# A change to a kernel

A Trainium2 kernel in raw Bass. Each change is traced through the code before it is run; then its result is given, and at the end why.

## The inputs

From the reference program:

~~~python
D_MODEL = 2048
BATCH = 1
SEQ = 256
DEPTH = 1
D_CONV = D_MODEL // 2
CONV_GROUPS = 16
CONV_WIDTH = 3
D_ATTN = D_MODEL - D_CONV
N_HEADS = 8
HEAD_DIM = D_ATTN // N_HEADS
D_MIX = D_CONV + D_ATTN
D_IN = 4 * D_CONV + 4 * D_ATTN
MOBA_BLOCK = 256
MOBA_TOPK = 3
Q_CHUNK = 64
EPS = 1e-6
CONV_WIDTH_2 = D_MODEL // 2
CONV_KERNEL = 31
SSM_WIDTH = D_MODEL // 2
SSM_GROUP = 16
SSM_GROUPS = SSM_WIDTH // SSM_GROUP
SSM_STATE = 64
N_BRANCHES = 2
IN_WIDTH = 2 * CONV_WIDTH_2 + SSM_WIDTH + N_BRANCHES * D_MODEL
PEER_HEADS = 8
PEER_KEYS = 128
PEER_EXPERTS = PEER_KEYS * PEER_KEYS
PEER_QDIM = 256
PEER_HALF = PEER_QDIM // 2
PEER_TOPK = 16
PEER_TOKEN_BLOCK = 128
RMS_EPS = 1e-6
LN_EPS = 1e-5
DT_MIN = 1e-3
DT_MAX = 1e-1
_drawn_inputs = setup_inputs
def setup_inputs(seed=0):
    out = dict(first_inputs(seed))
    for name, value in second_inputs(seed + 1).items():
        if name != "x":
            out[name + "_2"] = value
    return out
def setup_inputs(seed=0):
    import zlib
    import numpy as np
    out = dict(_drawn_inputs(seed))
    spreads = {}
    factors = {'norm_mix_2': 3.772,
     'b_gate_2': 26.162,
     'conv_b_dw_2': 13.373,
     'conv_ln_g_2': 13.105,
     'conv_ln_b_2': 24.348,
     'ssm_a_re_2': 64.0,
     'ssm_a_im_2': 19.653,
     'ssm_log_dt_2': 20.602,
     'ssm_b_re_2': 31.662,
     'ssm_b_im_2': 31.44,
     'ssm_c_re_2': 32.6,
     'ssm_c_im_2': 30.749,
     'norm_final_2': 20.167,
     'norm_ffn_2': 13.841}
    for name, (base, spread) in spreads.items():
        noise = np.random.default_rng([zlib.crc32(name.encode()), seed]).standard_normal(out[name].shape)
        drawn = base * np.exp(spread * noise) if base else spread * noise
        out[name] = __import__('jax').numpy.asarray(drawn.astype(out[name].dtype))
    for name, factor in factors.items():
        out[name] = (out[name] * factor).astype(out[name].dtype)
    return out
~~~

## The kernel

This version passes the check below. Parts that the changes do not touch are left out, as marked.

~~~python
from contextlib import ExitStack, contextmanager
import concourse.bass as bass
import concourse.mybir as mybir
F32 = mybir.dt.float32
F32R = mybir.dt.float32r
I32 = mybir.dt.int32
U32 = mybir.dt.uint32
BF16 = mybir.dt.bfloat16
ALU = mybir.AluOpType
ACT = mybir.ActivationFunctionType
AX_X = mybir.AxisListType.X
P = 128
T = 256
TT = T // P
D = 2048
KD = D // P
HALF = D // 2
KH = HALF // P
HEADS = 8
HEAD_DIM = P
EPS = 1e-6
LN_EPS = 1e-5
GROUPS, STATE, GCH = 64, 64, 16
PAIRS = GROUPS // 2
HPAIRS = PAIRS // 2
CHUNK = 16
CHUNKS = T // CHUNK
TAPS2 = 31
PEER_H, PEER_K, KEYS = 8, 16, 128
# ... lines 30 to 32 left out
PICKS = PEER_H * PEER_K
KU = 8
UG = D - KU * P
CV = 1024
VG = D - CV
CBANKS = CV // 512
PRELOADED = (2, 3, 4)
QUERY_RING = [t for t in range(16) if t not in PRELOADED]
RING = 3
U_AT = len(QUERY_RING)
PAIR_SLABS = KEYS // 2
V_AT = U_AT + PAIR_SLABS
QUARTERS, QKEYS = 4, KEYS // 4
CLAIM = PAIR_SLABS // QUARTERS
# ... lines 47 to 58 stand in the diff
U_USES = [ROW[:TT * PICKS].count(b) for b in range(ROWS)]
GROUP = 4
GROUPS_T = P // GROUP
CHUNK_T = 8
AHEAD, HELD = 6, 6
DRAIN_SLABS = 3
# ... lines 65 to 115 left out
C_GATE, C_CB, C_LNG, C_LNB, C_SKIP = 128, 160, 168, 176, 184
C_FINAL = 192
# ... lines 118 to 124 left out
class Chain:
    def __init__(self, eng, sem):
        self.eng, self.sem, self.n, self.base = eng, sem, 0, 0
# ... lines 128 to 130 left out
    def wait(self, but=0):
        self.eng.wait_ge(self.sem, self.base + (self.n - but))
    def do(self, ins):
        self.step(ins)
        self.wait()
    @contextmanager
    def loop(self, start, end, steps):
        before = self.n
# ... lines 139 to 143 left out
def build(nc, d):
    ctx = ExitStack()
    with ctx:
        def sb(name, shape, dt=F32):
            return ctx.enter_context(nc.sbuf_tensor(name, shape, dt))
        def sem(name):
            return ctx.enter_context(nc.semaphore(name))
# ... lines 151 to 167 left out
        ps = ctx.enter_context(nc.psum_tensor("ps", [P, 8, 512], F32))
# ... lines 169 to 191 left out
        eps_c, ln_eps_c = small[:, 0:1], small[:, 1:2]
        att_nmax, att_max, att_sum, att_rsum = small[:, 2:4], small[:, 4:6], small[:, 6:8], small[:, 8:10]
        out_parts, out_ss, out_sd, out_rs = small[:, 54:58], small[:, 10:12], small[:, 12:14], small[:, 14:16]
# ... lines 195 to 197 left out
        out_cols = small[:, 16:24].rearrange("p (t c) -> p t c", t=TT)
# ... lines 199 to 206 left out
        y_tok = norm_ws[:, 0:TT * VG].rearrange("p (a b) -> p a b", a=TT)
# ... lines 208 to 224 left out
        second_half = x_f[:, 3584:3840].bitcast(BF16)[:, 0:TT * PICKS]
# ... lines 226 to 238 left out
        gain_diag, gain_b = pairs_f[:, 4096:6144], pairs_f[:, 6144:8192]
        y_out = pairs_f[:, 8192:12288].rearrange("p (t n) -> p t n", t=TT)
        out_junk = pairs_f[:, 12288:16384]
        rows = [work[:, 2048 + 1024 * n:3072 + 1024 * n] for n in range(BASE_ROWS)] \
# ... lines 243 to 247 left out
        ps_v = ps[:, 0:TT * CBANKS, :].rearrange("p (t c) n -> p t c n", t=TT)
# ... lines 249 to 289 left out
        spread_abs, hot_ready = sem("spread_abs"), sem("hot_ready")
        chosen, chosen_summed = sem("chosen"), sem("chosen_summed")
        whole_turned, dots_ready, gelu_ready, w_ready, w_turned = (
            sem(n) for n in ("whole_turned", "dots_ready", "gelu_ready", "w_ready", "w_turned"))
        pair_ready, pair_done, pair_copied = sem("pair_ready"), sem("pair_done"), sem("pair_copied")
        gathered = [sem(f"gathered{n}") for n in range(ROWS)]
        row_free = [sem(f"row_free{n}") for n in range(ROWS)]
# ... lines 297 to 302 stand in the diff
        M_TOK, M_S = [M_B + 4, M_B + 5], []
        TOKENS = [(t, g) for t in range(TT) for g in range(KU // 4, 4)]
        def tokens_after(n):
            return (2, 3) if n == 3 else ()
        for n in range(16):
            for u in tokens_after(n):
                M_TOK.append(M_B + 4 + len(M_TOK) + len(M_S))
# ... lines 310 to 313 left out
        def _(sp):
            for g in range(4):
                sp.dma_start(x_t[:, 4 * g:4 * g + 4, :], d["x"][:, 4 * g:4 * g + 4, :]).then_inc(x_in[g], 16)
            w_in, w_out, w_in2, w_val, w_gate, w_cv, w_out2, w_q = (d[n] for n in (
                "w_in", "w_out", "w_in_2", "ssm_w_val_2", "ssm_w_gate_2", "conv_w_out_2", "w_out_2", "peer_w_q_2"))
            def load(w, slab, last_tile):
                at = len(slab_ends)
                if at >= NSLAB:
                    sp.wait_ge(proj_done, slab_ends[at - NSLAB])
                sp.dma_start(w_raw[:, at % NSLAB, :], w[slab]).then_inc(raw_landed[at % NSLAB], 16)
                slab_ends.append(last_tile)
            slab_ends = []
            for t in range(32):
                if t == NSLAB:
                    sp.dma_start(b_nat, d["ssm_b"]).then_inc(b_in, 16)
                load(w_in, 4 * KH + t, TILE_IN + t + 1)
            for part in (0, 2, 1, 3):
                for t in range(KH):
                    load(w_in, part * KH + t, TILE_IN + len(slab_ends) + 1)
            for t in range(16):
                load(w_out, t, TILE_OUT + t + 1)
                if t == 8:
                    sp.wait_ge(y_final, 1 + KH)
                    sp.dma_start(ct, d["ssm_c"]).then_inc(c_in, 16)
# ... lines 338 to 348 left out
            sp.wait_ge(merged, KD)
            sp.dma_start(subt, d["peer_sub_keys_2"]).then_inc(subk_in, 16)
            for t in range(4, 16):
                load(w_out2, t, TILE_OUT2 + t + 1)
                if t in (8, 10, 12):
                    n = (t - 8) // 2
                    sp.dma_start(w_q_early[n], w_q[PRELOADED[n]]).then_inc(q_landed[n], 16)
            def load_tail(n, src):
                sp.dma_start(w_raw[:, n % RING, :], src).then_inc(tail_landed[n % RING], 16)
            for n, t in enumerate(QUERY_RING):
                sp.wait_ge(proj_done, TILE_OUT2 + 13 + n if n < RING else TILE_WQ + QUERY_RING[n - RING] + 1)
                load_tail(n, w_q[t])
                if n == RING - 1:
                    sp.wait_ge(proj_freed, freed(TILE_OUT2 + 16))
                    sp.dma_start(d["x_kept"], x_f).then_inc(x_kept, 16)
            for s in range(PAIR_SLABS):
                if s < RING:
                    sp.wait_ge(proj_done, TILE_WQ + QUERY_RING[U_AT + s - RING] + 1)
                else:
                    sp.wait_ge(u_done, s - RING + 1)
                load_tail(U_AT + s, d["peer_u_dense"][s])
                if s in (24, 40):
                    t = (24, 40).index(s)
                    sp.wait_ge(second_ready, t + 1)
                    sp.dma_start(d["second_kept"][t], second_half[:, t * PICKS:(t + 1) * PICKS]).then_inc(second_kept, 16)
            for s in range(PAIR_SLABS):
                if s < RING:
                    sp.wait_ge(u_done, PAIR_SLABS + s - RING + 1)
                else:
                    sp.wait_ge(v_done, s - RING + 1)
                load_tail(V_AT + s, d["peer_v_dense"][s])
# ... lines 380 to 390 stand in the diff
            nc.gpsimd.memset(ident[:, :], 0.0).then_inc(consts_set, 1)
            nc.gpsimd.memset(ones[:, :], 1.0).then_inc(consts_ready, 1)
            pool.wait_ge(consts_set, 1)
            nc.gpsimd.affine_select(out=ident[:, :], in_=ident[:, :], compare_op=ALU.not_equal, fill=1.0, base=0,
                                    pattern=[[-1, P]], channel_multiplier=1).then_inc(consts_ready, 1)
            nc.gpsimd.memset(mask, 0.0).then_inc(mask_set, 1)
# ... lines 397 to 413 left out
            part_of = {first * PEER_K: n + 1 for n, (first, last) in enumerate(HEAD_PARTS)} \
                | {PICKS + first * PEER_K: len(HEAD_PARTS) + n + 1 for n, (first, last) in enumerate(LATE_PARTS)}
            for g in range(TT * PICKS):
                if g in part_of:
                    pool.wait_ge(picks_ready, part_of[g])
                b = ROW[g]
                if USES[g] > 0:
                    pool.wait_ge(row_free[b], USES[g])
                elif b < BASE_ROWS:
# ... lines 423 to 426 left out
            for g in range(TT * PICKS):
                s = TT * PICKS + g
                b = ROW[s]
                if USES[s] > 0:
                    pool.wait_ge(row_free[b], USES[s])
                if g < len(LATE_ORDER):
                    if b >= BASE_ROWS:
                        pool.wait_ge(u_done, PAIR_SLABS)
                    elif b in (2, 3):
                        pool.wait_ge(chosen, TT * GROUPS_T)
                    elif b in (4, 5):
# ... lines 438 to 442 left out
        def _(pe):
# ... lines 444 to 504 left out
            def out_product(t, order, ready):
# ... lines 506 to 509 left out
                for k in order:
                    pe.wait_ge(y_final, ready(k))
                    src = HC0 + k if k < KH else Q0 + k - KH
                    mm = nc.tensor.matmul(ps_p[:, t % PSLOTS, :], w[:, k, :], slot(src), start=(k == order[0]), stop=(k == order[-1]))
                mm.then_inc(proj_done, 1)
            def wide_pair(i, early, ready, place):
# ... lines 516 to 521 left out
                for first, last in ((0, early), (early, KD)):
                    for j, (t, high, low, out) in enumerate(parts):
# ... lines 524 to 526 left out
                        for k in range(first, last):
# ... lines 528 to 541 left out
            def sum_square(n, count, q0, r):
# ... lines 543 to 545 left out
                nc.tensor.matmul(ps_n[:, 0:T], ones[:, :], sq[:, n % SQ, :], start=(n == 0),
                                 stop=(n == count - 1), skip_group_check=True).then_inc(sq_summed, 1)
# ... lines 548 to 553 left out
            for n in [*range(0, 8, 2), *range(8, KD)]:
                if n < 8:
                    pe.wait_ge(x_paired, n // 2 + 1)
                elif n < 12:
# ... lines 558 to 595 left out
            for t in range(8):
                wide_product(split_in(56 + t))
                for n in range(4):
                    if t < 2:
                        sum_square(4 * t + n, KH, 16, 10)
                    elif t in (4, 5):
# ... lines 602 to 717 left out
            def first_head(t, n):
                cols = slice(t * P, (t + 1) * P)
# ... lines 720 to 733 left out
            def turn_keys(t):
# ... lines 735 to 737 left out
                cols = slice(t * PICKS, (t + 1) * PICKS)
                nc.tensor.transpose(ps_keys[:, 0:P], first_key[:, cols], ident[:, :])
                nc.tensor.transpose(ps_keys[:, P:2 * P], second_key[:, cols], ident[:, :]).then_inc(keys_turned, 1)
# ... lines 741 to 765 left out
            def turn_weights(t):
                pe.wait_ge(w_ready, t + 1)
                nc.tensor.transpose(ps_turn[:, 2 * P + t * P:2 * P + (t + 1) * P], pick_w[:, t * PICKS:(t + 1) * PICKS], ident[:, :]).then_inc(w_turned, 1)
# ... lines 769 to 851 left out
            for t in range(TT):
# ... lines 853 to 857 left out
                mm.then_inc(block_done, 1)
        @block.scalar
        def _(act):
# ... lines 861 to 871 left out
            def split_minus_high(n):
# ... lines 873 to 876 left out
                nc.scalar.activation(w_high[:, i % NHIGH, :], w_raw[:, s % NSLAB, :], ACT.Copy, scale=-1.0).then_inc(minus_high, 1)
# ... lines 878 to 880 left out
            def square(n, q0, src):
                if q0 + n >= SQ:
                    act.wait_ge(sq_summed, q0 if n < SQ else q0 + n - SQ + 1)
                nc.scalar.activation(sq[:, n % SQ, :], src, ACT.Square).then_inc(squared, 1)
            def root(r, q_end, width, eps=eps_c, summed=sq_summed):
# ... lines 886 to 888 left out
                nc.scalar.activation(sdev[:, 0:T], ps_n[:, 0:T], ACT.Sqrt, bias=eps, scale=1.0 / width).then_inc(rooted, 1)
# ... lines 890 to 896 left out
            for n in range(12):
# ... lines 898 to 901 left out
                nc.scalar.activation(sq[:, n % SQ, :], x_t[:, n, :], ACT.Square).then_inc(squared, 1 if n < 11 else 5)
# ... lines 903 to 914 left out
            def head_inputs(head):
                act.wait_ge(sq_summed, KD)
                nc.scalar.activation(sq[:, 0, :], slot(head + Q0), ACT.Square).then_inc(head_squared, 1)
                nc.scalar.activation(sq[:, 1, :], slot(head + K0), ACT.Square).then_inc(head_squared, 1)
                act_copy(att_v, slot(head + V0)).then_inc(v_copied, 1)
            def one_head(head):
                act.wait_ge(head_summed, head + 1)
                act.wait_ge(rstd_ready, head + 1)
                nc.scalar.activation(sdev, ps_n, ACT.Sqrt, bias=eps_c, scale=1.0 / HEAD_DIM).then_inc(rooted, 1)
# ... lines 924 to 928 left out
                for j, (lo, hi) in enumerate(((0, P), (P, 3 * P))):
                    act.wait_ge(nmax_ready, head + 1)
                    nc.scalar.activation(att_p[:, lo:hi], att_s[:, lo:hi], ACT.Exp, bias=att_nmax[:, j:j + 1],
                                         scale=HEAD_DIM ** -0.5, accum_out=att_sum[:, j:j + 1]).then_inc(exp_ready, 1)
# ... lines 933 to 973 left out
            for k in range(KD):
# ... lines 975 to 979 left out
                src, dst = (Q0 + k, KH + k) if k < KH else (HC0 + k - KH, k - KH)
                act_copy(o_high[:, dst, :], slot(src)).then_inc(o_high_ready, 1)
                if k == 2:
                    conv_gate(7)
            def out_squares(tile0, split0, q0, c0, gained_at, beside=None):
                for n in range(KD):
# ... lines 986 to 991 left out
                    nc.scalar.activation(gained_at(n), x_t[:, n, :], ACT.Copy, scale=params[:, c0 + n:c0 + n + 1]).then_inc(gained, 1)
                    if beside is not None:
                        beside(n)
            def ssm_matrices(n):
# ... lines 996 to 1000 left out
                elif n == 12:
                    act.wait_ge(c_in, 16)
                    c_im = ct[:, 1].rearrange("p a b -> p (a b)")
                    nc.scalar.activation(c_im, c_im, ACT.Copy, scale=-1.0).then_inc(c_signed, 1)
            out_squares(TILE_OUT, SPLIT_OUT, 32, C_MIX, lambda n: gained_in[:, n, :], ssm_matrices)
            root(12, 1, D, summed=acc_summed)
# ... lines 1007 to 1014 left out
            def skip_matrix(a):
                nc.scalar.activation(skip_diag[:, a % 4, :], ident[:, :], ACT.Copy, scale=params[:, C_SKIP + a:C_SKIP + a + 1]).then_inc(skip_ready, 1)
# ... lines 1017 to 1025 left out
            for t, (kind, n) in enumerate(BRANCH):
# ... lines 1027 to 1030 left out
                if t > 0:
                    read_out(TILE_IN2, t, slot(BRANCH_SLOT[kind] + n), ACT.Sigmoid if kind == "sig" else ACT.Copy)
                if t in (SPLIT_AT - 3, SPLIT_AT - 2):
                    split_high(SPLIT_BRANCH + t - SPLIT_AT + 3)
                elif t in (SPLIT_AT, SPLIT_AT + 1):
# ... lines 1036 to 1046 left out
            for t in range(32):
                dst = slot(GA0 + t) if t < KD else slot(gb(t - KD))
                read_out(TILE_GATE, t, dst, ACT.Sigmoid, bias=params[:, C_GATE + t:C_GATE + t + 1])
# ... lines 1050 to 1053 left out
                elif t == SSM_OUT + 1:
                    for a in range(4):
                        ssm_gelu(a)
                elif t == LN_MEAN:
                    act.wait_ge(centred, 1)
                    nc.scalar.activation(sdev[:, 0:T], ps_n[:, 0:T], ACT.Copy, scale=1.0 / HALF).then_inc(rooted, 1)
                elif t == LN_SQUARE:
                    act.wait_ge(centred, 2)
                    for k in range(KH):
                        nc.scalar.activation(slot(LNSQ0 + k), slot(CONV0 + k), ACT.Square).then_inc(squared, 1)
                elif t == LN_VAR:
                    root(14, 56, HALF, ln_eps_c)
                elif t == LN_OUT:
                    for k in range(KH):
                        act.wait_ge(ln_scaled, k + 1)
                        nc.scalar.activation(slot(CONV0 + k), slot(CONV0 + k), ACT.Silu,
                                             bias=params[:, C_LNB + k:C_LNB + k + 1]).then_inc(conv_act, 1)
            for t in range(16):
# ... lines 1072 to 1074 left out
                elif t < 8:
                    skip_matrix(t)
                elif t in (11, 13):
# ... lines 1078 to 1085 left out
            for t in range(32):
# ... lines 1087 to 1089 left out
                read_out(TILE_VG, t, slot(val(u) + m), ACT.Copy if m < 2 else ACT.Sigmoid)
# ... lines 1091 to 1101 left out
            nc.scalar.activation(token_sd, ps_n[:, 0:16], ACT.Sqrt, bias=eps_c, scale=1.0 / D).then_inc(rooted, 1)
            def token_scaled(dst, src, t):
                return nc.scalar.activation(dst, src, ACT.Copy, scale=token_rs[:, t:t + 1])
# ... lines 1105 to 1136 left out
            def softmax_exp(t):
                cols = slice(t * PICKS, (t + 1) * PICKS)
                act.wait_ge(best_ready, t + 1)
                nc.scalar.activation(gates[:, cols], gates[:, cols], ACT.Exp).then_inc(best_exp, 1)
            def keys_out(t):
                cols = slice(t * PICKS, (t + 1) * PICKS)
                act.wait_ge(keys_turned, t + 1)
                act_copy(first_t[:, cols], ps_keys[:, 0:P])
                act_copy(second_t[:, cols], ps_keys[:, P:2 * P]).then_inc(keys_copied, 1)
            def spread_second(c):
                src = d["second_kept"].rearrange("t p n -> (t p n)")[c * CHUNK_T * P:(c + 1) * CHUNK_T * P]
                act.dma_start(spread[:, c % 2, :], src.unsqueeze(0).broadcast_to([P, CHUNK_T * P])).then_inc(spread_in[c % 2], 16)
            def second_compared(c):
# ... lines 1150 to 1153 left out
                nc.scalar.activation(hot, spread[:, c % 2, :], ACT.Abs, bias=minus_key).then_inc(spread_abs, 1)
# ... lines 1155 to 1157 left out
                nc.scalar.activation(hot, hot, ACT.Relu, bias=one_c, scale=-1.0).then_inc(hot_ready, 1)
# ... lines 1159 to 1162 left out
            def dots_gelu(t):
                cols = slice(t * PICKS, (t + 1) * PICKS)
                act.wait_ge(dots_ready, t + 1)
                nc.scalar.activation(pick_w[:, cols], dots[:, cols], ACT.Gelu_apprx_tanh).then_inc(gelu_ready, 1)
            act.wait_ge(iota_ready, 3)
            for s in range(PAIR_SLABS):
                if s == 20:
                    softmax_exp(0)
                elif s == 28:
                    keys_out(0)
                elif s == 2 * CLAIM:
                    for b in range(BASE_ROWS, BASE_ROWS + EARLY_ROWS):
                        act.wait_ge(row_free[b], U_USES[b])
                elif s == 44:
                    softmax_exp(1)
                elif s == 45:
                    keys_out(1)
                elif s == 3 * CLAIM:
# ... lines 1181 to 1183 left out
                elif s == PAIR_SLABS - 2:
                    for b in (2, 3):
                        act.wait_ge(row_free[b], U_USES[b])
# ... lines 1187 to 1206 left out
            act.wait_ge(v_done, CLAIM + 1)
            for k in range(KD):
                nc.scalar.activation(gain_diag[:, k * P:(k + 1) * P], ident[:, :], ACT.Copy,
                                     scale=params[:, C_FINAL + k:C_FINAL + k + 1]).then_inc(gain_turned, 1)
            for c in range(4):
                act.wait_ge(gain_spread, c + 1)
# ... lines 1213 to 1229 stand in the diff
            v = nc.vector
            v.memset(eps_c, EPS).then_inc(eps_ready, 1)
            v.memset(ln_eps_c, LN_EPS).then_inc(eps_ready, 1)
            v.memset(ps_p, 0.0).then_inc(proj_freed, PSLOTS)
            v.memset(ps_o, 0.0).then_inc(out_ready, 1)
            def gain_input(g):
# ... lines 1236 to 1264 left out
            def invert_root(r):
                dve.wait_ge(rooted, r)
                v.reciprocal(rstd[:, 0:T], sdev[:, 0:T]).then_inc(rstd_ready, 1)
# ... lines 1268 to 1284 left out
            def scal(out, in0, s1, s2, op0, op1):
                own.do(v.tensor_scalar(out, in0, s1, s2, op0, op1))
            def stt(out, in0, s, in1, op0, op1):
                own.do(v.scalar_tensor_tensor(out=out, in0=in0, scalar=s, in1=in1, op0=op0, op1=op1))
            def tt(out, a, b, op):
                own.do(v.tensor_tensor(out, a, b, op))
# ... lines 1291 to 1361 left out
            own.do(v.reciprocal(t1, t0))
# ... lines 1363 to 1378 left out
            while n < CHUNK:
# ... lines 1380 to 1382 left out
                for c, (p, q, op) in enumerate(((by_re, by_im, ALU.subtract), (by_im, by_re, ALU.add))):
                    own.step(v.tensor_tensor(s0, re, p, ALU.mult))
                    own.do(v.tensor_tensor(s1, im, q, ALU.mult))
                    own.do(v.tensor_tensor(powers[:, c, n:2 * n, :], s0, s1, op))
# ... lines 1387 to 1391 left out
            own.do(v.memset(b_diag, 0.0))
# ... lines 1393 to 1395 left out
            for c, (p, q, op) in enumerate(((f_re, f_im, ALU.subtract), (f_im, f_re, ALU.add))):
                input_tile(LAM_AFTER + 4 + c)
                own.step(v.tensor_tensor(pw3, b_nat[:, 0, :, :], p, ALU.mult))
                own.do(v.tensor_tensor(pw4, b_nat[:, 1, :, :], q, ALU.mult))
                for s in range(2):
                    half = slice(s * STATE, (s + 1) * STATE)
# ... lines 1402 to 1406 left out
            def conv_tap(tap):
                lag = 2 - tap
                for n in range(KH):
# ... lines 1410 to 1413 left out
                    else:
                        ins = v.scalar_tensor_tensor(out=y[:, lag:T], in0=u[:, 0:T - lag], scalar=w, in1=y[:, lag:T],
# ... lines 1416 to 1419 left out
            for head in range(HEADS):
                input_tile(24 + 4 * head + 1)
                dve.wait_ge(rooted, head + 2)
                v.reciprocal(rstd, sdev).then_inc(rstd_ready, 1)
# ... lines 1424 to 1432 left out
                own.do(v.tensor_tensor(att_s, ps_s, mask, ALU.add))
                own.step(v.tensor_reduce(att_max[:, 0:1], att_s[:, 0:P], AX_X, ALU.max))
                own.do(v.tensor_reduce(att_max[:, 1:2], att_s[:, P:3 * P], AX_X, ALU.max))
# ... lines 1436 to 1438 left out
                own.do(v.reciprocal(att_rsum, att_sum))
# ... lines 1440 to 1443 left out
                if head == HEADS - 2:
                    dve.wait_ge(proj_freed, freed(BG0))
                    own.do(v.tensor_tensor(slot(CG0, KH), slot(CG0, KH), slot(HC0, KH), ALU.mult))
# ... lines 1447 to 1480 left out
            for k in range(KD):
                src, dst = (Q0 + k, KH + k) if k < KH else (HC0 + k - KH, k - KH)
                dve.wait_ge(o_high_ready, KD + k + 1)
                v.tensor_tensor(o_low[:, dst, :], slot(src), o_high[:, dst, :], ALU.subtract).then_inc(o_low_ready, 1)
# ... lines 1485 to 1506 left out
            def operand_low(count, src, dst):
                dve.wait_ge(o_high_ready, count)
                v.tensor_tensor(o_low[:, dst, :], src, o_high[:, dst, :], ALU.subtract).then_inc(o_low_ready, 1)
# ... lines 1510 to 1513 left out
            def scan(half):
                dve.wait_ge(bu_freed, 16 * (half + 1))
                pairs = slice(HPAIRS * half, HPAIRS * half + HPAIRS)
                def rotate(here, source, j, width):
                    by_re, by_im = (prod[n][:, 0:2 * HPAIRS * width].rearrange("p (c r k) -> p c r k", c=2, r=HPAIRS) for n in range(2))
                    part = lambda c: source[:, c].unsqueeze(1).broadcast_to([P, 2, HPAIRS, width])
                    power = lambda table: table[:, :, j, pairs].unsqueeze(3).broadcast_to([P, 2, HPAIRS, width])
                    own.wait()
                    own.step(v.tensor_tensor(by_re, part(0), power(powers), ALU.mult))
                    own.step(v.tensor_tensor(by_im, part(1), power(crossed), ALU.mult))
# ... lines 1524 to 1531 left out
                last = xs[:, CHUNK - 1]
                for k in range(1, CHUNKS):
                    rotate(last[:, :, :, k:k + 1], last[:, :, :, k - 1:k], CHUNK - 1, 1)
                for j in range(CHUNK - 1):
                    rotate(xs[:, j, :, :, 1:CHUNKS], last[:, :, :, 0:CHUNKS - 1], j, CHUNKS - 1)
# ... lines 1537 to 1541 left out
            def conv(first, count, low, lags, base=SPLIT_GATE):
                for n in range(first, first + count):
                    dve.wait_ge(proj_freed, freed(TILE_IN2 + BRANCH.index(("sig", n)) + 1))
                    own.step(v.tensor_tensor(slot(GLU0 + n), slot(GLU0 + n), slot(SIG0 + n), ALU.mult))
                for lag in range(TAPS2):
                    for n in range(first, first + count):
                        own.wait(count - 1)
# ... lines 1549 to 1558 left out
            def centre():
                dve.wait_ge(rooted, 13)
                acc = slots[:, CONV0:CONV0 + KH, :]
                own.do(v.tensor_tensor(acc, acc, sdev[:, 0:T].unsqueeze(1).broadcast_to([P, KH, T]), ALU.subtract))
                v.tensor_copy(small[:, 46:47], small[:, 0:1]).then_inc(centred, 1)
                v.tensor_copy(small[:, 47:48], small[:, 0:1]).then_inc(rstd_ready, 1)
            def scale_conv():
                dve.wait_ge(rooted, 14)
                v.reciprocal(ln_rstd, sdev[:, 0:T]).then_inc(rstd_ready, 1)
# ... lines 1568 to 1576 left out
            def beside_scan(j):
                if j == 5:
                    centre()
                elif j == 10:
                    scale_conv()
                elif j in LOW_STEPS:
                    split_low(SPLIT_GATE + 19 + LOW_STEPS.index(j))
            def gate_values(u):
                dve.wait_ge(proj_freed, freed(TILE_VG + 4 * u + 4))
                own.do(v.tensor_tensor(slot(val(u), 2), slot(val(u), 2), slot(val(u) + 2, 2), ALU.mult))
# ... lines 1587 to 1626 left out
            v.reciprocal(token_rs, token_sd.rearrange("p (t c) -> p t c", t=TT)[:, :, 0]).then_inc(rstd_ready, 1)
            s4 = tk_s.rearrange("p (h c k) -> p h c k", h=PEER_H, c=2)
            def best16(src, val, idx):
                n = range(len(src))
                for half in range(2):
                    at = slice(8 * half, 8 * half + 8)
                    for m in n:
                        own.step(v.max(val[m][:, at], src[m]))
                    own.wait()
                    for m in n:
                        own.step(v.max_index(idx[m][:, at], val[m][:, at], src[m]))
                    if half == 0:
                        for m in n:
                            own.step(v.match_replace(src[m], val[m][:, at], src[m], -3.0e38))
                    own.wait()
            def head_picks(t, h):
# ... lines 1643 to 1651 left out
                own.do(v.tensor_tensor(tk_cand.rearrange("p (a b) -> p a b", a=16),
# ... lines 1653 to 1655 left out
            def experts(t, first, last):
                own.wait()
                dve.wait_ge(iota_ready, 1)
                n, at = (last - first) * PEER_K, slice(first * PEER_K, last * PEER_K)
                keys = slice(first * 2 * PEER_K, last * 2 * PEER_K)
                own.step(v.tensor_scalar(tk_hi[:, at], tk_pos[:, at], 4, None, ALU.logical_shift_right))
                own.step(v.tensor_scalar(tk_lo[:, at], tk_pos[:, at], 15, None, ALU.bitwise_and))
                own.do(v.tensor_copy(tk_if[:, keys], tk_iu[:, keys]))
                own.step(v.tensor_copy(tk_hif[:, at], tk_hi[:, at]))
                own.do(v.tensor_copy(tk_lof[:, at], tk_lo[:, at]))
                i4 = tk_if[:, keys].rearrange("p (h c k) -> p h c k", h=last - first, c=2)
                hot = onehot[:, 0:n * 16].rearrange("p (n a) -> p n a", a=16)
                hot4 = onehot[:, 0:n * 16].rearrange("p (h k a) -> p h k a", h=last - first, k=PEER_K)
                e1, e2 = (key[:, t * PICKS + first * PEER_K:t * PICKS + last * PEER_K] for key in (first_key, second_key))
                for c, (pos, e) in enumerate(((tk_hif, e1), (tk_lof, e2))):
                    own.do(v.tensor_tensor(hot, pos[:, at].unsqueeze(2).broadcast_to([P, n, 16]),
                                           iota16.unsqueeze(1).broadcast_to([P, n, 16]), ALU.is_equal))
                    own.do(v.tensor_tensor(hot4, hot4, i4[:, :, c, :].unsqueeze(2).broadcast_to([P, last - first, PEER_K, 16]), ALU.mult))
                    own.do(v.tensor_reduce(e, hot, AX_X, ALU.add))
                ids = picks[:, t * P + first * PEER_K:t * P + last * PEER_K]
                ins = v.scalar_tensor_tensor(out=ids, in0=e1, scalar=float(KEYS), in1=e2, op0=ALU.mult, op1=ALU.add)
                ins.then_inc(picks_ready, 1)
            def less_best(t):
                cols = slice(t * PICKS, (t + 1) * PICKS)
                own.wait()
                v.tensor_copy(second_half[:, cols], second_key[:, cols]).then_inc(second_ready, 1)
                g = gates[:, cols].rearrange("p (h k) -> p h k", h=PEER_H)
                best = tk_best.rearrange("p (h k) -> p h k", h=PEER_H)
                v.tensor_tensor(g, best, best[:, :, 0:1].broadcast_to([P, PEER_H, PEER_K]), ALU.subtract).then_inc(best_ready, 1)
            def softmax(t):
                g = gates[:, t * PICKS:(t + 1) * PICKS].rearrange("p (h k) -> p h k", h=PEER_H)
                dve.wait_ge(best_exp, t + 1)
                own.do(v.tensor_reduce(head_sum, g, AX_X, ALU.add))
                own.do(v.reciprocal(head_rs, head_sum))
                own.do(v.tensor_tensor(g, g, head_rs.unsqueeze(2).broadcast_to([P, PEER_H, PEER_K]), ALU.mult))
            def dot_row(g):
                b = ROW[g]
                dve.wait_ge(gathered[b], 16 * (USES[g] + 1))
                v.scalar_tensor_tensor(out=rows[b], in0=rows[b], scalar=1.0, in1=h_tok[:, g // PICKS, :], op0=ALU.mult,
                                       op1=ALU.mult, accum_out=dots[:, g:g + 1]).then_inc(row_free[b], 1)
            def choose(g):
                dve.wait_ge(chosen, g + 1)
                for a in range(GROUP):
                    tok = GROUP * g + a
                    picked = ps[:, g % 4, a * P:(a + 1) * P]
                    ins = v.scalar_tensor_tensor(out=picked, in0=iota_key, scalar=first_t[:, tok:tok + 1], in1=picked, op0=ALU.is_equal,
                                                 op1=ALU.mult, accum_out=whole_t[:, tok:tok + 1])
                ins.then_inc(chosen_summed, 1)
            def sum_dots(t):
                cols = slice(t * PICKS, (t + 1) * PICKS)
                dve.wait_ge(whole_turned, t + 1)
                v.scalar_tensor_tensor(out=dots[:, cols], in0=ps_turn[:, t * P:(t + 1) * P], scalar=token_rs[:, t:t + 1], in1=dots[:, cols],
                                       op0=ALU.mult, op1=ALU.add).then_inc(dots_ready, 1)
            def weigh(t):
                cols = slice(t * PICKS, (t + 1) * PICKS)
                dve.wait_ge(gelu_ready, t + 1)
                v.tensor_tensor(pick_w[:, cols], pick_w[:, cols], gates[:, cols], ALU.mult).then_inc(w_ready, 1)
            def weights_out(t):
                dve.wait_ge(w_turned, t + 1)
                own.do(v.tensor_copy(weight_t[:, t * P:(t + 1) * P], ps_turn[:, 2 * P + t * P:2 * P + (t + 1) * P]))
# ... lines 1716 to 1723 left out
            def add_row(g):
                s = TT * PICKS + g
                b, t = ROW[s], g // PICKS
                dve.wait_ge(gathered[b], 16 * (USES[s] + 1))
                if g % PICKS == 0:
                    v.tensor_scalar(y_tok[:, t, :], rows[b], pick_w[:, g:g + 1], None, ALU.mult).then_inc(row_free[b], 1)
                else:
                    v.scalar_tensor_tensor(out=y_tok[:, t, :], in0=rows[b], scalar=pick_w[:, g:g + 1], in1=y_tok[:, t, :],
                                           op0=ALU.mult, op1=ALU.add).then_inc(row_free[b], 1)
                dve.wait_ge(row_free[b], USES[s] + 1)
# ... lines 1734 to 1750 stand in the diff
            head_picks(0, 0)
            experts(0, 0, 1)
            dve.wait_ge(misc_freed, M_TOK[1] + 1)
            row_dots(0, 7)
            head_picks(0, 1)
            experts(0, 1, 2)
            row_dots(7, 19)
            head_picks(0, 2)
            experts(0, 2, 3)
            row_dots(19, 31)
# ... lines 1761 to 1763 left out
            row_dots(31, 44)
# ... lines 1765 to 1768 left out
            for h in range(8):
                row_dots(44 + 8 * h, 52 + 8 * h)
# ... lines 1771 to 1773 left out
                if h == 3:
                    experts(1, 0, 4)
            experts(1, 4, 8)
            less_best(1)
            dve.wait_ge(misc_freed, M_TOK[3] + 1)
            row_dots(108, 160)
# ... lines 1780 to 1791 stand in the diff
            weigh(0)
            for g in range(GROUPS_T + 3, GROUPS_T + AHEAD - 1):
                choose(g)
            weights_out(0)
            choose(GROUPS_T + AHEAD - 1)
            for g in range(GROUPS_T):
                if g == GROUPS_T - HELD + 1:
                    sum_dots(1)
                elif g == GROUPS_T - 3:
                    weigh(1)
                elif g == GROUPS_T - 1:
                    weights_out(1)
                place(g)
                if g > 0 and g - 1 + AHEAD < GROUPS_T:
                    choose(GROUPS_T + g - 1 + AHEAD)
            for g in range(GROUPS_T, TT * GROUPS_T):
# ... lines 1808 to 1820 stand in the diff
    kts = w.shape[0] // P
    n = SLAB // kts
    return w.reshape(kts, P, w.shape[1] // n, n).transpose(2, 1, 0, 3).reshape(-1, P, SLAB)
def table_parts(u, v):
    u_dense = u[:, 0:KU * P].reshape(PAIR_SLABS, 2, P, KU, P).transpose(0, 4, 1, 3, 2).reshape(PAIR_SLABS, P, 2 * KU * P)
    v_dense = v[:, 0:CV].reshape(PAIR_SLABS, 2, P, CV).transpose(0, 2, 1, 3).reshape(PAIR_SLABS, P, 2 * CV)
    return {"peer_u_dense": u_dense, "peer_v_dense": v_dense, "peer_u_rows": u[:, KU * P:], "peer_v_rows": v[:, CV:]}
def by_partition(a):
    return a.reshape(-1, P).T
def turned(inputs, np):
# ... lines 1831 to 1844 left out
    for n, name in enumerate(("ssm_c_re_2", "ssm_c_im_2")):
        part = inputs[name][0].reshape(KH, KH, GCH, STATE)
        for g in range(KH):
            c[STATE * (g % 2):STATE * (g % 2) + STATE, n, :, GCH * g:GCH * g + GCH] = part[:, g].transpose(2, 0, 1)
    return {"x": inputs["x"][0].T.reshape(KD, P, T).transpose(1, 0, 2), "params": params, "ssm_rates": rates, "ssm_b": b, "ssm_c": c,
            "peer_sub_keys_2": inputs["peer_sub_keys_2"][0].transpose(3, 0, 1, 2).reshape(P, 16, KEYS)}
def kernel(**inputs):
# ... lines 1852 to 1863 left out
    aps["out"] = nc.dram_tensor("out_y", (1, T, D), F32, kind="ExternalOutput").ap()
    aps["x_kept"] = nc.dram_tensor("x_kept", (P, KD * T), F32, kind="Internal").ap()
    aps["second_kept"] = nc.dram_tensor("second_kept", (TT, P, PICKS), BF16, kind="Internal").ap()
# ... lines 1867 to 1869 left out
~~~

## The check

Each version is built for the chip and then run in the instruction-level simulator with its race detector on. The run must end, and the outputs must be finite and agree with the reference within bounds. A version can fail by a data race, a semaphore race, a deadlock, NaN or inf, wrong values, a read of memory that it has not written, or a refusal by the build. The simulator fills memory that was never written with NaN and refuses most reads of bytes that still belong to an earlier tile.

## Change 1, to the kernel above

~~~diff
--- before.py
+++ after.py
@@ -47,12 +47,18 @@
 BASE_ROWS, EARLY_ROWS, MORE_ROWS = 6, 4, 2
 ROWS = BASE_ROWS + EARLY_ROWS + MORE_ROWS
 EARLY_COUNT = 100
-LATE_ORDER = (0, 1, 10, 11, 2, 3, 4, 5)
+FIRST_ORDER = (6, 7, 8, 9, 0, 1, 2, 3, 4, 5)
+LAST_ORDER = (4, 5, 0, 1)
+LAST_ROWS = 8
+LAST_AT = TT * PICKS - LAST_ROWS
+LATE_ORDER = (10, 11, 0, 1, 2, 3, 4, 5)
 def row_of(s):
     if s < EARLY_COUNT:
-        return s % (BASE_ROWS + EARLY_ROWS)
+        return FIRST_ORDER[s % len(FIRST_ORDER)]
+    if s < LAST_AT:
+        return (s - EARLY_COUNT) % BASE_ROWS
     if s < TT * PICKS:
-        return (s - EARLY_COUNT) % BASE_ROWS
+        return LAST_ORDER[(s - LAST_AT) % len(LAST_ORDER)]
     return LATE_ORDER[(s - TT * PICKS) % len(LATE_ORDER)]
 ROW = [row_of(s) for s in range(2 * TT * PICKS)]
 USES = [ROW[:s].count(ROW[s]) for s in range(len(ROW))]
@@ -297,6 +303,7 @@
         block_done, x_turned, x_added = sem("block_done"), sem("x_turned"), sem("x_added")
         y_ready, out_squared, out_added, out_rooted, normed, stored = (
             sem(n) for n in ("y_ready", "out_squared", "out_added", "out_rooted", "normed", "stored"))
+        half_squared, gain_applied, rs_ready, scaled = (sem(n) for n in ("half_squared", "gain_applied", "rs_ready", "scaled"))
         def freed(n):
             return n + PSLOTS
         M_B = 0
@@ -380,11 +387,17 @@
                 if s == CLAIM + RING:
                     sp.wait_ge(x_kept, 16)
                     sp.dma_start(pairs_f[:, 0:4096], d["x_kept"]).then_inc(x_back_in, 16)
-            for t in range(TT):
-                for part in range(4):
-                    cols = slice(part * 512, (part + 1) * 512)
-                    sp.wait_ge(normed, 4 * t + part + 1)
-                    sp.dma_start(d["out"][0, t * P:(t + 1) * P, cols], y_out[:, t, cols]).then_inc(stored, 16)
+            def store(t, part):
+                cols = slice(part * 512, (part + 1) * 512)
+                sp.dma_start(d["out"][0, t * P:(t + 1) * P, cols], y_out[:, t, cols]).then_inc(stored, 16)
+            for part in range(4):
+                sp.wait_ge(normed, part + 1)
+                store(0, part)
+            for n in range(2):
+                sp.wait_ge(scaled, n + 1)
+                store(1, n)
+                sp.wait_ge(normed, 4 + n + 1)
+                store(1, CBANKS + n)
             sp.wait_ge(stored, 16 * 4 * TT)
         @block.gpsimd
         def _(pool):
@@ -1213,17 +1226,27 @@
                 act_copy(gain_b[:, c * 512:(c + 1) * 512], ps[:, 4 + c, :]).then_inc(gain_ready, 1)
             nc.scalar.activation(small[:, 52:53], eps_c, ACT.Sqrt)
             act.wait_ge(v_done, 2 * CLAIM)
-            for t in range(TT):
-                act.wait_ge(y_ready, t + 1)
-                nc.scalar.activation(out_junk[:, t * 1024:t * 1024 + VG], y_tok[:, t, :], ACT.Square,
-                                     accum_out=out_cols[:, t, CBANKS:CBANKS + 1]).then_inc(out_squared, 1)
+            act.wait_ge(y_ready, 1)
+            nc.scalar.activation(out_junk[:, 0:VG], y_tok[:, 0, :], ACT.Square, accum_out=out_cols[:, 0, CBANKS:CBANKS + 1]).then_inc(out_squared, 1)
             for t in range(TT):
                 act.wait_ge(block_done, t + 1)
                 for c in range(CBANKS):
                     nc.scalar.activation(out_junk[:, 2048 + 1024 * t + 512 * c:2560 + 1024 * t + 512 * c], ps_v[:, t, c, :], ACT.Square,
                                          accum_out=out_cols[:, t, c:c + 1]).then_inc(out_squared, 1)
-                act.wait_ge(out_added, t + 1)
-                nc.scalar.activation(out_sd[:, t:t + 1], out_ss[:, t:t + 1], ACT.Sqrt, bias=eps_c, scale=1.0 / D).then_inc(out_rooted, 1)
+                if t == 0:
+                    act.wait_ge(out_added, 1)
+                    nc.scalar.activation(out_sd[:, 0:1], out_ss[:, 0:1], ACT.Sqrt, bias=eps_c, scale=1.0 / D).then_inc(out_rooted, 1)
+            last = 2 * TT * PICKS - 1
+            act.wait_ge(row_free[ROW[last]], USES[last] + 1)
+            nc.scalar.activation(out_junk[:, 1024:1536], y_tok[:, 1, 0:512], ACT.Square,
+                                 accum_out=out_cols[:, 1, CBANKS:CBANKS + 1]).then_inc(out_squared, 1)
+            act.wait_ge(out_added, 2)
+            nc.scalar.activation(out_sd[:, 1:2], out_ss[:, 1:2], ACT.Sqrt, bias=eps_c, scale=1.0 / D).then_inc(out_rooted, 1)
+            act.wait_ge(gain_applied, 1)
+            act.wait_ge(rs_ready, 1)
+            for c in range(CBANKS):
+                cols = slice(c * 512, (c + 1) * 512)
+                nc.scalar.activation(y_out[:, 1, cols], y_out[:, 1, cols], ACT.Copy, scale=out_rs[:, 1:2]).then_inc(scaled, 1)
         @block.vector
         def _(dve):
             own = Chain(dve, dve_step)
@@ -1734,17 +1757,34 @@
             def add_residual_rows(t):
                 dve.wait_ge(x_turned, t + 1)
                 v.tensor_tensor(y_tok[:, t, :], y_tok[:, t, :], ps_x[:, t, 0:VG], ALU.add).then_inc(y_ready, 1)
-            def finish(t):
-                dve.wait_ge(out_squared, TT + CBANKS * (t + 1))
-                v.tensor_reduce(out_ss[:, t:t + 1], out_cols[:, t, 0:CBANKS + 1], AX_X, ALU.add).then_inc(out_added, 1)
-                dve.wait_ge(out_rooted, t + 1)
-                own.do(v.reciprocal(out_rs[:, t:t + 1], out_sd[:, t:t + 1]))
+            def normed_part(t, part):
+                cols = slice(part * 512, (part + 1) * 512)
+                src = ps_v[:, t, part, :] if part < CBANKS else y_tok[:, t, part * 512 - CV:part * 512 - CV + 512]
+                v.scalar_tensor_tensor(out=y_out[:, t, cols], in0=src, scalar=out_rs[:, t:t + 1],
+                                       in1=gain_b[:, cols], op0=ALU.mult, op1=ALU.mult).then_inc(normed, 1)
+            def first_squares():
+                dve.wait_ge(out_squared, 1 + CBANKS)
+                v.tensor_reduce(out_ss[:, 0:1], out_cols[:, 0, 0:CBANKS + 1], AX_X, ALU.add).then_inc(out_added, 1)
+            def first_finish():
+                dve.wait_ge(out_rooted, 1)
+                own.do(v.reciprocal(out_rs[:, 0:1], out_sd[:, 0:1]))
                 dve.wait_ge(gain_ready, 4)
                 for part in range(4):
-                    cols = slice(part * 512, (part + 1) * 512)
-                    src = ps_v[:, t, part, :] if part < CBANKS else y_tok[:, t, part * 512 - CV:part * 512 - CV + 512]
-                    v.scalar_tensor_tensor(out=y_out[:, t, cols], in0=src, scalar=out_rs[:, t:t + 1],
-                                           in1=gain_b[:, cols], op0=ALU.mult, op1=ALU.mult).then_inc(normed, 1)
+                    normed_part(0, part)
+            def apply_gain():
+                dve.wait_ge(out_squared, 1 + 2 * CBANKS)
+                v.tensor_tensor(y_out[:, 1, 0:CV], ps_v[:, 1, :, :].rearrange("p c n -> p (c n)"), gain_b[:, 0:CV], ALU.mult).then_inc(gain_applied, 1)
+            def last_finish():
+                v.scalar_tensor_tensor(out=out_junk[:, 1536:2048], in0=y_tok[:, 1, 512:VG], scalar=1.0, in1=y_tok[:, 1, 512:VG], op0=ALU.mult,
+                                       op1=ALU.mult, accum_out=out_cols[:, 1, CBANKS + 1:CBANKS + 2]).then_inc(half_squared, 1)
+                dve.wait_ge(half_squared, 1)
+                dve.wait_ge(out_squared, 1 + 2 * CBANKS + 1)
+                v.tensor_reduce(out_ss[:, 1:2], out_cols[:, 1, 0:CBANKS + 2], AX_X, ALU.add).then_inc(out_added, 1)
+                dve.wait_ge(out_rooted, 2)
+                v.reciprocal(out_rs[:, 1:2], out_sd[:, 1:2]).then_inc(rs_ready, 1)
+                dve.wait_ge(rs_ready, 1)
+                for part in range(CBANKS, 4):
+                    normed_part(1, part)
             def row_dots(first, last):
                 for g in range(first, last):
                     dot_row(g)
@@ -1780,12 +1820,16 @@
             softmax(0)
             row_dots(160, 240)
             softmax(1)
-            row_dots(240, TT * PICKS)
+            row_dots(240, LAST_AT)
             dve.wait_ge(keys_copied, TT)
-            for g in range(TT * PICKS - len(set(ROW[TT * PICKS - BASE_ROWS:TT * PICKS])), TT * PICKS):
-                dve.wait_ge(row_free[ROW[g]], U_USES[ROW[g]])
+            for b in range(BASE_ROWS):
+                dve.wait_ge(row_free[b], ROW[:LAST_AT].count(b))
             for g in range(GROUPS_T + 1):
                 choose(g)
+                if g % 2 == 1 and g // 2 < LAST_ROWS:
+                    dot_row(LAST_AT + g // 2)
+            for b in LAST_ORDER:
+                dve.wait_ge(row_free[b], U_USES[b])
             sum_dots(0)
             for g in range(GROUPS_T + 1, GROUPS_T + 3):
                 choose(g)
@@ -1808,13 +1852,17 @@
                 place(g)
             for g in range(TT * PICKS):
                 add_row(g)
-                if g == PICKS + 64:
-                    add_residual_rows(0)
-                    dve.wait_ge(y_ready, 1)
-            add_residual_rows(1)
-            dve.wait_ge(y_ready, 2)
-            for t in range(TT):
-                finish(t)
+                if g in (PICKS + 64, PICKS + 72):
+                    t = (g - PICKS) // 72
+                    add_residual_rows(t)
+                    dve.wait_ge(y_ready, t + 1)
+                elif g == PICKS + 112:
+                    first_squares()
+                elif g == PICKS + 116:
+                    first_finish()
+                elif g == PICKS + 120:
+                    apply_gain()
+            last_finish()
 _DIRECT = ["w_in", "w_out", "w_in_2", "conv_w_out_2", "ssm_w_val_2", "ssm_w_gate_2", "w_out_2", "peer_w_q_2"]
 _IN_SLABS = ("w_in", "w_out", "w_in_2", "conv_w_out_2", "ssm_w_val_2", "ssm_w_gate_2", "w_out_2", "peer_w_q_2")
 def in_slabs(w):
~~~

### Trace

1. The hunks in order.
- H1: `row_of` changes. Early rows follow `FIRST_ORDER`, the last 8 U rows (s = 248..255) follow `LAST_ORDER`, and V rows follow a new `LATE_ORDER`. `ROW`, `USES`, `U_USES` change; `gathered` and `row_free` are touched.
- H2: four new semaphores `half_squared`, `gain_applied`, `rs_ready`, `scaled`.
- H3: SP stores for t = 1 wait on `scaled` and `normed`.
- H4: ACT tail: squares, roots, and an in-place Copy of `y_out[:, 1, 0:1024]`; `out_cols`, `out_squared`.
- H5: DVE `finish` is split into `first_squares`, `first_finish`, `apply_gain`, `last_finish`.
- H6: 8 `dot_row` calls move among the `choose` calls; `row_free` waits are rewritten.
- H7: `add_residual_rows(1)` and the t = 0 finish move inside the `add_row` loop.

2. Row counts (H1). PICKS = 128, LAST_AT = 248.
- s 0..99: buffers 0..9, ten uses each.
- s 100..247: 148 rows = 24·6 + 4, so buffers 0..3 get 25 and buffers 4, 5 get 24. Counts before LAST_AT: 35, 35, 35, 35, 34, 34.
- s 248..255: 4, 5, 0, 1, 4, 5, 0, 1. U_USES: 0→37, 1→37, 2→35, 3→35, 4→36, 5→36, 6..9→10, 10 and 11→0.
- V rows g 0..7: 10, 11, 0, 1, 2, 3, 4, 5; last s = 511, 255 % 8 = 7, buffer 5.
All waits on `gathered`/`row_free` are derived from these tables, so they move together.

3. Pool U loop, first uses. s 0..3 now use buffers 6..9, with USES = 0 and `b >= BASE_ROWS`. The printed code has `if USES[g] > 0 ... elif b < BASE_ROWS:`; buffers 6..9 have no printed first-use wait beyond `picks_ready`. Before, buffer 0 came first, and whatever wait guards base rows held the later gathers into 6..9 by queue order. Do buffers 6..9 alias memory still in use at s = 0? Lines 243–247 and 423–426 are left out. The printed condition singles out base rows as the ones needing a wait, so this stays an open risk and not a finding.

4. Can the moved `dot_row` calls deadlock (H6)? `dot_row(248 + g//2)` runs after `choose(g)` for g = 1, 3, …, 15.
- Gather 248 into buffer 4 needs `row_free[4] >= 34`, met once `row_dots(240, 248)` ends. Gather 252 needs 35, given by `dot_row(248)`. No cycle there.
- `choose(g)` waits on `chosen`, which follows the U slabs. ACT at `s == PAIR_SLABS - 2` waits `row_free[b] >= U_USES[b]` for b in (2, 3), which is 35, reached before LAST_AT since `LAST_ORDER` avoids 2 and 3.
- ACT at `2 * CLAIM` waits for 6..9 at 10, reached by s = 93.
- ACT at `s == 3 * CLAIM` has its body left out (1181–1183). A wait there on buffers 0, 1, 4 or 5 at full `U_USES` would close a cycle through `chosen`; buffers 10, 11 have U_USES 0. The printed lines show no such wait.

5. Does `sum_dots(0)` read finished `dots`? It reads columns 0..127. The new waits cover 0..5 at the pre-LAST_AT counts, then 4, 5, 0, 1 at U_USES 36, 36, 37, 37. Buffers 6..9 had no DVE wait in the old code either, and their instructions precede those waited on in the same FIFO queue. `sum_dots(1)` reads columns 248..255, written by the moved calls, which the `LAST_ORDER` wait precedes. `dot_row` touches SBUF only, so interleaving it with `choose` adds no PSUM access.

6. Pool V loop, first uses. g 0, 1 (buffers 10, 11, USES 0) wait `u_done >= 64`. g 2, 3 (buffers 0, 1) wait `row_free >= 37`. g 4, 5 wait 35 and `chosen >= 64`. g 6, 7 wait 36 and a condition left out. The conditions key on `b`, so the new order keeps them. Previously buffers 0, 1 went before the `u_done` wait; they now go later, which only adds order for them.

7. Residual timing (H7). g = 192: t = 64 // 72 = 0. g = 200: t = 72 // 72 = 1. `y_tok[:, 1]` is first written at g = 128 by `tensor_scalar`, so the add at 200 lands on initialised data and is not overwritten; rows 201..255 accumulate on top, and the sum is the same up to rounding. Row 200 is complete by `add_row`'s own `row_free` wait; `y_ready >= 2` holds row 201. Does `x_turned >= 2` depend on later DVE work? The PE lines are left out; all `place(g)` calls precede the loop, and `x_turned >= 1` was already awaited at g = 192.

8. `out_squared` increments, all from ACT, in order: y_tok0 (1), t0 c0, c1 (2, 3), t1 c0, c1 (4, 5), y_tok1 half (6).
- `first_squares` waits 3: columns 0, 1, 2 of `out_cols[:, 0]` are written.
- `apply_gain` waits 5: ACT's reads of `ps_v[:, 1]` (banks 2, 3) are complete, and they followed `block_done >= 2`, so no bank is shared with ACT or with the PE writer.
- `last_finish` waits 6.
`first_finish` reads banks 0, 1 after wait 3, while ACT may read banks 2, 3: different banks.

9. Cycle between ACT and DVE? DVE g = 240 waits `out_squared` 3 (ACT needs `y_ready` 1, `block_done` 1), gives `out_added` 1. ACT roots, gives `out_rooted` 1; DVE g = 244 takes it. ACT waits `block_done` 2, gives 4, 5; DVE g = 248 proceeds. ACT waits `row_free[5] >= USES[511] + 1` = 36 + 31 + 1 = 68, given at g = 255. ACT gives 6, DVE gives `out_added` 2, ACT `out_rooted` 2, DVE `rs_ready`. Every wait has an earlier giver, provided `block_done` does not depend on the row adds; the old code gives no printed sign that it does.

10. New accesses in `last_finish`.
- `out_cols` is `small[:, 16:24]` as 2 × 4, so column `CBANKS + 1` = 3 is `small[:, 23]`, in bounds. It is written by the DVE accumulate, waited by `half_squared`, and the reduce over 0:4 reads four written columns: banks 2, 3, `y_tok[0:512]`, `y_tok[512:1024]`, together all 2048 values.
- `out_junk[:, 1024:1536]` (ACT) and `[1536:2048]` (DVE) are disjoint.
- ACT reads `y_tok[:, 1, 0:512]` after row 255's increment; DVE only reads `y_tok` from then on.
- The `accum_out` form matches `dot_row`'s, float32 in SBUF.

11. `y_out[:, 1]`. `apply_gain` writes columns 0:1024 from one PSUM input spanning two contiguous banks; the Trainium skill's "Advanced Engine Details and Errata" says trn2 allows one instruction to read several banks. `gain_ready >= 4` was awaited at g = 244. ACT scales in place after `gain_applied` and `rs_ready`. DVE's `normed_part(1, 2..3)` writes 1024:2048 after its own `rs_ready` wait. The product is src · gain · rs in both halves.

12. Stores (H3). `normed` reaches 1..4 for t = 0, then 5, 6 for parts 2, 3. n = 0: `scaled` 1 → part 0, `normed` 5 → part 2. n = 1: `scaled` 2 → part 1, `normed` 6 → part 3. Eight stores, 128 = 16·4·2, matching the final wait.

13. Weighing. No fault follows from the printed lines. The riskiest new printed access is ACT's read of `y_tok[:, 1, 0:512]`, closed by `act.wait_ge(row_free[ROW[last]], USES[last] + 1)`. Residual risks lie in omitted lines: the early gathers into buffers 6..9 (a race), and the waits at `3 * CLAIM` and `x_turned` (a deadlock). The forecast is a pass.

Verdict before the run: it passes the check (chance of passing: 66 in 100).

### Result

The version passed the check. It also gave the right result on a Trainium2 chip.

## Why change 1 passed

A near version failed with a data race:

~~~text
PsumBankConflict: PSUM bank conflict (core 0): DVE READ(ps) and the earlier Activation READ(ps) both use PSUM bank 2, partitions 0-31, and nothing orders them: the earlier instruction is Activation instruction #939 and engine DVE is only synchronized with Activation instructions through #938.
Prior Instruction I-15052 : ACT Activation wait:S[block_done]>=2 out=[dt.float32@pairs_set+15360:[[32768, 128], [1, 512]], dt.float32@small_set+20:[[64, 128], [1, 1]]] in=[dt.float32@ps_set+1024:[[4096, 128], [1, 512]], 0, 1, 0] func=ActivationFunctionType.Square  update:S[out_squared]++1
[cut]
~~~

From that version to this one:

~~~diff
--- before.py
+++ after.py
@@ -1773,5 +1773,5 @@
                     normed_part(0, part)
             def apply_gain():
-                dve.wait_ge(block_done, 2)
+                dve.wait_ge(out_squared, 1 + 2 * CBANKS)
                 v.tensor_tensor(y_out[:, 1, 0:CV], ps_v[:, 1, :, :].rearrange("p c n -> p (c n)"), gain_b[:, 0:CV], ALU.mult).then_inc(gain_applied, 1)
             def last_finish():
~~~

The change adds `apply_gain`, a VectorE read of `ps_v[:, 1, :, :]` (PSUM banks 2 and 3, with `CBANKS` = 2), inside the `add_row` loop. ScalarE may then still be squaring `ps_v[:, 1, c, :]`.

The deciding rule is in the Trainium skill, "PSUM — Partial Sum Buffer": two engines on one bank and quadrant collide, reads against reads included, and colliding readers mostly get wrong data. The message agrees.

The protecting line is `dve.wait_ge(out_squared, 1 + 2 * CBANKS)`, value 5. ScalarE alone increments `out_squared`: 1 for `y_tok[:, 0]`, 2 and 3 for banks 0 and 1, 4 and 5 for banks 2 and 3. At 5 both squares are complete. They followed `act.wait_ge(block_done, t + 1)`, so TensorE's writes are covered too.

The near version waited `block_done` at 2, which orders the read after TensorE only. ScalarE's I-15052 waits on that same value and reads `ps_set+1024`, which is 2 × 512, bank 2: the t = 1, c = 0 Square. The VectorE instruction is cut from the message, but the reader is `apply_gain`: its wait is the only line that differs, and no other printed VectorE read of bank 2 follows `first_finish`. In the original kernel, `finish(1)` waited `TT + CBANKS * (t + 1)` = 6, the last square, before reading those banks. The near version on a chip: not run.

The trace in hindsight. The forecast was right. Step 8 decided it: it counted `out_squared` to 5 and closed banks 2 and 3 against ScalarE. Step 13 ranked a different access as riskiest.

Step 9's "given at g = 255" holds: recounted, 36 + 31 + 1 = 68. Step 4's "reached by s = 93" holds too: buffers 6..9 have their tenth uses at s = 90..93.

Steps 3, 4, 6, 7 and 9 rested on left-out lines. The pass settles their doubts for the checked run: first gathers into buffers 6..9, the `3 * CLAIM` waits, `x_turned` and `block_done`.

To carry over. When a change adds or moves a VectorE read of PSUM banks that ScalarE may still be reading, check that the waits before it cover ScalarE's completion on those banks; where ScalarE's read waits on the same value of the matmul's semaphore, a wait on that semaphore alone releases both readers together.
